# A change to a kernel

A Trainium2 kernel in Tile. Each change is traced through the code before it is run; then its result is given, and at the end why.

## The inputs

From the reference program:

~~~python
D_MODEL = 1024
BATCH = 1
SEQ = 1024
DEPTH = 1
DEC_BATCH = 8
DEC_SEQ = 4
PAST_LEN = 4096
PAGE_SIZE = 128
ATTN_WIDTH = D_MODEL // 2
HEAD_DIM = 64
N_HEADS = ATTN_WIDTH // HEAD_DIM
N_KV_HEADS = 2
GROUP = N_HEADS // N_KV_HEADS
KV_WIDTH = N_KV_HEADS * HEAD_DIM
WINDOW = 128
POOL_WIDTH = D_MODEL - ATTN_WIDTH
POOL_WINDOWS = (2, 4, 8, 16)
N_POOL_GROUPS = len(POOL_WINDOWS)
POOL_GROUP_WIDTH = POOL_WIDTH // N_POOL_GROUPS
POOL_STATE = max(POOL_WINDOWS) - 1
IN_WIDTH = ATTN_WIDTH + 2 * KV_WIDTH + POOL_WIDTH
MIX_WIDTH = ATTN_WIDTH + POOL_WIDTH
D_FF = ((8 * D_MODEL + 3 * 256 - 1) // (3 * 256)) * 256
PLE_DIM = 256
EPS = 1e-6
kernel_name = "hymba_pool_swa_sink_decoder_step"
_drawn_inputs = setup_inputs
def setup_inputs(seed: int = 0) -> dict:
    key = jax.random.key(seed)
    ks = jax.random.split(key, 24)
    f32 = jnp.float32
    def nrm(k, shape, scale):
        return jax.random.normal(k, shape, f32) * scale
    def gain(k, shape):
        return 1.0 + 0.1 * jax.random.normal(k, shape, f32)
    return {
        "x_prompt": nrm(ks[0], (BATCH, SEQ, D_MODEL), 1.0),
        "x_sample": nrm(ks[1], (DEC_BATCH, DEC_SEQ, D_MODEL), 1.0),
        "p_prompt": nrm(ks[2], (DEPTH, BATCH, SEQ, PLE_DIM), 1.0),
        "p_sample": nrm(ks[3], (DEPTH, DEC_BATCH, DEC_SEQ, PLE_DIM), 1.0),
        "cache_k": nrm(ks[4], (DEPTH, DEC_BATCH, WINDOW, N_KV_HEADS, HEAD_DIM), 1.0),
        "cache_v": nrm(ks[5], (DEPTH, DEC_BATCH, WINDOW, N_KV_HEADS, HEAD_DIM), 1.0),
        "state_pool": nrm(ks[6], (DEPTH, DEC_BATCH, POOL_STATE, POOL_WIDTH), 1.0),
        "norm_mix_pre": gain(ks[7], (DEPTH, D_MODEL)),
        "norm_mix_post": gain(ks[8], (DEPTH, D_MODEL)),
        "norm_ffn_pre": gain(ks[9], (DEPTH, D_MODEL)),
        "norm_ffn_post": gain(ks[10], (DEPTH, D_MODEL)),
        "w_in": nrm(ks[11], (DEPTH, D_MODEL, IN_WIDTH), D_MODEL ** -0.5),
        "w_out": nrm(ks[12], (DEPTH, MIX_WIDTH, D_MODEL), MIX_WIDTH ** -0.5),
        "attn_sinks": nrm(ks[13], (DEPTH, N_HEADS), 0.5),
        "w_pool": nrm(ks[14], (DEPTH, N_POOL_GROUPS, POOL_GROUP_WIDTH, POOL_GROUP_WIDTH), POOL_GROUP_WIDTH ** -0.5),
        "pool_scale": gain(ks[15], (DEPTH, POOL_WIDTH)),
        "w_gate": nrm(ks[16], (DEPTH, D_MODEL, D_FF), D_MODEL ** -0.5),
        "w_up": nrm(ks[17], (DEPTH, D_MODEL, D_FF), D_MODEL ** -0.5),
        "w_down": nrm(ks[18], (DEPTH, D_FF, D_MODEL), D_FF ** -0.5),
        "w_ple": nrm(ks[19], (DEPTH, PLE_DIM, D_MODEL), PLE_DIM ** -0.5),
        "w_ple_gate": nrm(ks[20], (DEPTH, D_MODEL, D_MODEL), D_MODEL ** -0.5),
    }
def setup_inputs(seed=0):
    import zlib
    import numpy as np
    out = dict(_drawn_inputs(seed))
    spreads = {}
    factors = {'attn_sinks': 8.0}
    for name, (base, spread) in spreads.items():
        noise = np.random.default_rng([zlib.crc32(name.encode()), seed]).standard_normal(out[name].shape)
        drawn = base * np.exp(spread * noise) if base else spread * noise
        out[name] = __import__('jax').numpy.asarray(drawn.astype(out[name].dtype))
    for name, factor in factors.items():
        out[name] = (out[name] * factor).astype(out[name].dtype)
    return out
~~~

## The kernel

This version passes the check below. Parts that the changes do not touch are left out, as marked.

~~~python
from contextlib import ExitStack
import numpy as np
import concourse.bass as bass
import concourse.tile as tile
from concourse import mybir
from concourse._compat import with_exitstack
from concourse.masks import make_identity
F32 = mybir.dt.float32
F32R = mybir.dt.float32r
AF = mybir.ActivationFunctionType
ALU = mybir.AluOpType
AX = mybir.AxisListType
P = 128
D = 1024
KC = D // P
SEQ = 1024
NDEC, DSEQ = 8, 4
T = SEQ + NDEC * DSEQ
G = 3
N = T // G
NS = (N,) * G
OFF = tuple(N * g for g in range(G + 1))
NX = N
TB = 3
WIN = 128
NB = SEQ // WIN
PW = (2, 4, 8, 16)
PST = 15
FFC = 22
REST = 2
PLE_DIRECT = 4
LEFT = FFC - 1
TRIPLES = 2 * LEFT // 3
W_LOOK = 6
BLOCKS = 9
DECODE = (
    (2, "C02", "P5", "-", "P2"),
    (1, "v15", "P1", "-", "P2"),
    (0, "v19", "P0", "+", "v15"),
    (0, "v28", "v15", "+", "P3"),
    (0, "C10", "v19", "+", "P3"),
# ... lines 42 to 51 left out
    (12, "v18", "v17", "-", "P9"),
    (13, "C21", "P13", "-", "v18"),
    (13, "C20", "v30", "-", "C21"),
    (14, "C11", "v18", "-", "P14"),
)
COPIED = (1, 5, 9, 11)
PRODUCTS = {"first": (0, 1, 2, 3, 4, 5, 9), "last": (6, 7, 8, 10, 11, 12, 13, 14)}
KEPT = ("C00", "P5", "P9")
EARLY_EMBED = 2
SIDE = (0, 1, 2)
PLE = 256
EPS = 1e-6
NEG = -1.0e30
UPRE = 16
UEXT = PST + DSEQ
ULEN = UPRE + SEQ + NDEC * UEXT
W_PAIRS = 4
W_RAW = 3
WARM = 9
A_SLOTS = 28
@with_exitstack
def trunk_kernel(
    ctx: ExitStack,
    tc: tile.TileContext,
    x,
    p,
# ... lines 78 to 85 left out
    w_pg,
    w_ple,
    gains,
    pscale,
# ... lines 90 to 105 left out
):
    nc = tc.nc
    te, ve, se, ge = nc.tensor, nc.vector, nc.scalar, nc.gpsimd
    cpool = ctx.enter_context(tc.tile_pool(name="cpool", bufs=1))
    apool = ctx.enter_context(tc.tile_pool(name="apool", bufs=1))
    top = ctx.enter_context(ExitStack())
    def open_pool(name, bufs=1):
        return top.enter_context(tc.tile_pool(name=name, bufs=bufs, reuse_waits="tile"))
    wpool, spool, fpool = open_pool("wpool"), open_pool("spool", 2), open_pool("fpool")
    psum = ctx.enter_context(tc.tile_pool(name="psum", bufs=8, space=bass.MemoryType.PSUM))
    dpool = ctx.enter_context(tc.tile_pool(name="dpool", bufs=1, space=bass.MemoryType.DRAM))
    cnt = [0]
    def nm(s):
        cnt[0] += 1
        return f"{s}{cnt[0]}"
    def act_tile(shape, dt=F32, s="a"):
        return apool.tile(shape, dt, tag="a", bufs=A_SLOTS, name=nm(s))
    def half(g, dt=F32, s="h"):
        return act_tile([P, 4, NS[g]], dt, s)
    pinned = [False]
    def mt(out, src):
        ins = te.transpose(out, src, ident)
        if pinned[0]:
            tc.keep_in_program_order(ins)
    def mm(*args, **kw):
        ins = te.matmul(*args, **kw)
        if pinned[0]:
            tc.keep_in_program_order(ins)
    def bank():
        return psum.tile([P, 512], F32, tag="b", name=nm("b"))
    def tmp(n, s="t", dt=F32):
        return spool.tile([P, n], dt, tag="tmp", bufs=tmps[0], name=nm(s), padded_shape=[P, NX])
    tmps = [6]
    def const(shape, src=None, s="c", dt=F32, pool=None):
        t = (pool or cpool).tile(shape, dt, name=nm(s))
        if src is not None:
            nc.scalar.dma_start(t, src)
        return t
# ... lines 144 to 163 left out
    def fix(ins):
        if fixed[0]:
            tc.keep_in_program_order(ins)
    def split(hi, lo, src, eng=ve):
        fix(se.copy(hi, src))
        fix(eng.tensor_tensor(lo, src, hi.bitcast(F32), op=ALU.subtract))
    raws, pairs = {}, {}
    def w_load(j):
        if j >= limit[0] or j in raws:
            return
        src, shape = plan[j]
        t = wpool.tile(shape, F32, tag="wr", bufs=W_RAW, name=nm("wr"))
        nc.sync.dma_start(t, src)
        raws[j] = t
    def w_tile(shape, s):
        return wpool.tile(shape, F32R, tag="wp", bufs=2 * W_PAIRS, name=nm(s))
    def w_split(j):
        if j >= limit[0] or j in pairs:
            return
        w_load(j)
        shape = plan[j][1]
        hi, lo = w_tile(shape, "wh"), w_tile(shape, "wl")
        split(hi, lo, raws[j])
        pairs[j] = (hi, lo)
    lazy = [False]
    def weights(j, ahead=W_PAIRS - 1):
        for i in range(j, j + (0 if lazy[0] else ahead) + 1):
            w_split(i)
            w_load(i + 1)
        return pairs[j]
    def add_plan(src, shape):
        plan.append((src, shape))
        return len(plan) - 1
    U0 = [add_plan(w_in[6 + c], [P, KC, P]) for c in range(4)]
    WK = add_plan(w_in[0], [P, KC, P])
    WV = add_plan(w_in[1], [P, KC, P])
    WQ = [add_plan(w_in[2 + c], [P, KC, P]) for c in range(4)]
    WOP = [add_plan(w_out_a[1, j], [P, 4, 256]) for j in range(2)]
    WOA, WO = [[], [], []], [[None] * 4, [None] * 4]
# ... lines 203 to 209 left out
    def gemm(ps, ops, start=True, stop=True):
        last = len(ops) - 1
        for i, (wh, wl, xh, xl) in enumerate(ops):
            mm(ps, wh, xh, start=start and i == 0, stop=False)
            mm(ps, wh, xl, start=False, stop=False)
            mm(ps, wl, xh, start=False, stop=stop and i == last)
    def ops8(w, xs):
        wh, wl = w
        return [
            (wh[:, k, :], wl[:, k, :], xs[k // 4][0][:, k % 4, :], xs[k // 4][1][:, k % 4, :])
            for k in range(KC)
        ]
    def rstd_first(acc):
# ... lines 223 to 227 left out
        sd = spool.tile([P, TB], F32, tag="sd", name=nm("sd"))
        fix(se.activation(sd, sm[:, :TB], AF.Sqrt, bias=epst, scale=1.0 / D))
        fix(ve.reciprocal(sd, sd))
        hl = spool.tile([P, 2, TB], F32R, tag="hl", name=nm("hl"))
# ... lines 232 to 248 left out
    def rstd_steps(acc, wait=14, keep=lambda ins: ins):
        w = acc.shape[1] // 4
        sm = bank()
        for j in range(4):
            mm(sm[32 * j : 32 * j + 32, :w], ones[:, :32], acc[:, j * w : (j + 1) * w], start=True, stop=True)
        t = act_tile([P, 2 * (TB * P + w)], F32R, "dg")
        dgs = [t[:, h * TB * P : h * TB * P + 4 * w] for h in range(2)]
        hl = t[:, 2 * TB * P :].rearrange("p (h k) -> p h k", h=2)
        sd = cpool.tile([P, w], F32, tag="sw", bufs=2, name=nm("sw"))
        keep(se.activation(sd, sm[:, :w], AF.Sqrt, bias=epst, scale=1.0 / D))
        keep(ve.reciprocal(sd, sd))
        keep(ve.tensor_copy(hl[:, 0], sd))
        keep(ve.tensor_tensor(hl[:, 1], sd, hl[:, 0].bitcast(F32), op=ALU.subtract))
        for h in range(2):
            part = hl[:, h].bitcast(F32).unsqueeze(1).to_broadcast([P, 4, w])
            leads = lead.unsqueeze(2).to_broadcast([P, 4, w])
            keep(ve.tensor_tensor(dgs[h].rearrange("p (i k) -> p i k", i=4), leads, part, op=ALU.mult))
        yield 6, wait
        ps = bank()
        for h in range(2):
            mm(ps[:, : 4 * w], ones_r, dgs[h], start=h == 0, stop=h == 1)
        return ps[:, : 4 * w]
    def acc_rows():
        t = act_tile([P, 4, NX], s="acc")
        return [t[:, g, : NS[g]] for g in range(G)]
    def sum_halves(sqs, acc, eng=ve):
        a, b = sqs
        fix(eng.tensor_tensor(a, a, b, op=ALU.add))
        fix(eng.tensor_tensor(a[:, 0:2, :], a[:, 0:2, :], a[:, 2:4, :], op=ALU.add))
        fix(eng.tensor_tensor(acc, a[:, 0, :], a[:, 1, :], op=ALU.add))
    def bc4(r):
        return r.unsqueeze(1).to_broadcast([P, 4, r.shape[1]])
    def load(dst, src):
        tc.keep_in_program_order(nc.sync.dma_start(dst, src))
    tc.keep_in_program_order(se.activation(const([P, 1]), epst, AF.Sqrt))
    warm = bank()
    for _ in range(WARM):
        te.matmul(warm[:, :P], ones, ones, start=True, stop=True)
    xr = {}
    def x_load(g, h, n=1):
        xr[g, h] = half(g, s="xr")
        for c in range(0, 4, 4 // n):
            cs = slice(c, c + 4 // n)
            k = slice(4 * h + c, 4 * h + c + 4 // n)
            load(xr[g, h][:, cs, :], x[:, k, OFF[g] : OFF[g + 1]])
    xs, acc1, r1 = [[None] * 2 for _ in range(G)], acc_rows(), [None] * G
    def x_low(g, h, *cs):
        hi, lo = xs[g][h]
        for c in cs:
            gc = gn[:, 0, 4 * h + c : 4 * h + c + 1]
            fix(
                ve.scalar_tensor_tensor(
                    lo[:, c, :], xr[g, h][:, c, :], gc, hi[:, c, :].bitcast(F32), op0=ALU.mult, op1=ALU.subtract
                )
            )
    def x_operand(g, h, lows=4):
        xs[g][h] = half(g, F32R), half(g, F32R)
        for c in range(4):
            gc = gn[:, 0, 4 * h + c : 4 * h + c + 1]
            fix(se.activation(xs[g][h][0][:, c, :], xr[g, h][:, c, :], AF.Identity, scale=gc))
            if c < lows:
                x_low(g, h, c)
    def x_squares(g, *hs):
        for h in hs:
            fix(se.activation(xr[g, h], xr[g, h], AF.Square))
    def x_sums(g):
        sum_halves([xr[g, h] for h in range(2)], acc1[g])
    def u_load(c, h):
        j = U0[c]
        if h == 0:
            shape = plan[j][1]
            raws[j] = act_tile(shape) if c == 3 else wpool.tile(shape, F32, tag="wr", bufs=W_RAW, name=nm("wr"))
        load(raws[j][:, 4 * h : 4 * h + 4, :], plan[j][0][:, 4 * h : 4 * h + 4, :])
    def u_split(c, h):
        j = U0[c]
        if h == 0:
            pairs[j] = w_tile(plan[j][1], "wh"), w_tile(plan[j][1], "wl")
        split(*(t[:, 4 * h : 4 * h + 4, :] for t in pairs[j]), raws[j][:, 4 * h : 4 * h + 4, :])
# ... lines 327 to 356 left out
        load(dst, src)
    wpl = wpool.tile([P, 4, P], F32, tag="wr", bufs=W_RAW, name="wpl")
    nc.sync.dma_start(wpl, w_pool)
    mixp, mixa = [None] * G, [None] * G
    def mix_tiles(g):
        return half(g, F32R, "mh"), half(g, F32R, "ml")
    wpl2 = fpool.tile([P, 2, 4, P], F32R, name=nm("wpl"))
    wplh, wpll = wpl2[:, 0], wpl2[:, 1]
    sts = fpool.tile([P, 8 * NDEC * PST + 4 * 16 + 4 * PST], F32, name=nm("sts"))
    n = 4 * NDEC * PST
    stt, pso = (sts[:, i * n : (i + 1) * n].rearrange("p (c b t) -> p c b t", c=4, t=PST) for i in range(2))
    pfx = sts[:, 2 * n : 2 * n + 64].rearrange("p (c t) -> p c t", c=4)
    ppo = sts[:, 2 * n + 64 :].rearrange("p (c t) -> p c t", c=4)
    nc.scalar.dma_start(pfx, pfix)
    nc.sync.dma_start(stt, st)
    def toks(a, g):
        lo, hi = UPRE + OFF[g], UPRE + min(SEQ, OFF[g + 1])
        parts = [(a[:, lo:hi], slice(0, hi - lo))]
        if hi - lo < NS[g]:
            d = a[:, UPRE + SEQ : ULEN].rearrange("p (b t) -> p b t", t=UEXT)
            parts.append((d[:, :, PST:], slice(hi - lo, NS[g])))
        return parts
    def like(a, v):
        return a.rearrange("p (b t) -> p b t", t=DSEQ) if len(v.shape) == 3 else a
    us, ups = [], {}
    for c in range(4):
        ue = act_tile([P, ULEN])
        ge.memset(ue[:, 0:UPRE], 0.0)
        us.append(ue)
    def u_decode(c):
        return us[c][:, UPRE + SEQ : ULEN].rearrange("p (b t) -> p b t", t=UEXT)
    def u_prod(c, g, h):
        if h == 0:
            ups[c, g] = bank()
        ps = ups[c, g][:, : NS[g]]
        wh, wl = pairs[U0[c]]
        xh, xl = xs[g][h]
        second, third = [(wh, xl), (wl, xh)][:: -1 if (c, g, h) == (0, 0, 0) else 1]
        for k in range(4):
            mm(ps, wh[:, 4 * h + k, :], xh[:, k, :], start=h == 0 and k == 0, stop=False)
            mm(ps, second[0][:, 4 * h + k, :], second[1][:, k, :], start=False, stop=False)
        for k in range(4):
            mm(ps, third[0][:, 4 * h + k, :], third[1][:, k, :], start=False, stop=h == 1 and k == 3)
    def u_evict(c, g):
        for v, cols in toks(us[c], g):
            fix(ve.tensor_tensor(v, like(ups[c, g][:, cols], v), like(r1[g][:, cols], v), op=ALU.mult))
    def u_norm(steps, g):
        try:
            next(steps)
        except StopIteration as e:
            fix(se.copy(acc1[g], e.value))
            r1[g] = acc1[g]
# ... lines 409 to 474 left out
    def u_mix(c):
        for g in range(G):
            ps = bank()
            hi, lo = mixp[g][0][:, c, :], mixp[g][1][:, c, :]
            gemm(ps[:, : NS[g]], [(wplh[:, c, :], wpll[:, c, :], hi, lo)])
            gc = psc[:, c : c + 1]
            se.activation(hi, ps[:, : NS[g]], AF.Identity, scale=gc)
            ve.scalar_tensor_tensor(lo, ps[:, : NS[g]], gc, hi.bitcast(F32), op0=ALU.mult, op1=ALU.subtract)
    qkv = []
    def project(i, j, g):
        ps = bank()
        gemm(ps[:, : NS[g]], ops8(weights(j), xs[g]))
        ve.tensor_tensor(qkv[i][:, OFF[g] : OFF[g + 1]], ps[:, : NS[g]], r1[g], op=ALU.mult)
    PROJ = [WK, WV, *WQ]
# ... lines 489 to 541 left out
    def softmax(*parts):
        scale = 0.125
        held = []
        for t, nh, sk, nsk in parts:
            mx = spool.tile([P, nh], F32, tag="mx", name=nm("mx"))
            fix(ve.tensor_reduce(mx, t, axis=AX.X, op=ALU.max))
            nmx = spool.tile([P, nh], F32, tag="nmx", name=nm("nmx"))
            fix(ve.scalar_tensor_tensor(nmx, mx, -scale, nsk, op0=ALU.mult, op1=ALU.min))
            es = spool.tile([P, nh], F32, tag="es", name=nm("es"))
# ... lines 551 to 553 left out
        for (t, nh, _, _), (nmx, es) in zip(parts, held):
            se.activation(es, es, AF.Exp)
            sm = spool.tile([P, nh], F32, tag="sm", name=nm("sm"))
# ... lines 557 to 561 left out
        for (t, nh, _, _), (_, es), sm in zip(parts, held, sums):
# ... lines 563 to 566 left out
    def m4(i):
        return am[:, i, :].unsqueeze(1).to_broadcast([P, 4, WIN])
    def v4(a):
        return a.rearrange("p (c k) -> p c k", k=WIN)
# ... lines 571 to 573 left out
        lo = b * WIN + WIN - nk
# ... lines 575 to 605 left out
    def weigh(t):
        for kv in range(2):
            hs = slice(4 * kv, 4 * kv + 4)
            softmax((t[:, hs, :], 4, skp[:, hs], nskp[:, hs]))
    def turned(b, t):
        ptc = act_tile([P, 8, WIN])
        ptp = act_tile([P, 8, WIN]) if b else None
        for kv in range(2):
            ps = bank()
            hs = slice(4 * kv, 4 * kv + 4)
            for c in range(4):
                mt(ps[:, c * P : (c + 1) * P], t[:, 4 * kv + c, :])
            fix(ve.tensor_tensor(ptc[:, hs, :], v4(ps), m4(2), op=ALU.mult))
            if b:
                fix(ve.tensor_tensor(ptp[:, hs, :], v4(ps), m4(3), op=ALU.mult))
        return ptc, ptp
# ... lines 622 to 642 left out
    NK = 2 * WIN + NDEC * DSEQ
# ... lines 644 to 656 left out
        for rows, ps in sides:
# ... lines 658 to 662 left out
    def dturned(t):
        pt = act_tile([P, 6, P])
        n = NDEC * DSEQ
        ps, pn = bank(), bank()
        for i in range(4):
            mt(ps[:, i * P : (i + 1) * P], t[:, i // 2, i % 2 * P : (i % 2 + 1) * P])
        for kv in range(2):
            mt(pn[:n, kv * P : (kv + 1) * P], t[:, kv, 2 * WIN :])
        se.copy(pt[:, 0:4, :], ps.rearrange("p (b c) -> p b c", c=P))
        se.copy(pt[:n, 4:6, :], pn[:n, : 2 * P].rearrange("p (b c) -> p b c", c=P))
        return pt
# ... lines 674 to 694 left out
    def out_pool(m, g):
        wh, wl = weights(WOP[m // 2], 1)
        cols = slice((m % 2) * P, (m % 2 + 1) * P)
        ps = bank()
        hi, lo = mixp[g]
        gemm(ps[:, : NS[g]], [(wh[:, k, cols], wl[:, k, cols], hi[:, k, :], lo[:, k, :]) for k in range(4)])
        se.copy(ys[g][0][:, m, :], ps[:, : NS[g]])
    acc = acc_rows()
    def squares_into(acc_g, src, first, eng=ve):
        if first:
            se.activation(acc_g, src, AF.Square)
        else:
            sq = tmp(src.shape[-1], "sq")
            se.activation(sq, src, AF.Square)
            eng.tensor_tensor(acc_g, acc_g, sq, op=ALU.add)
    def out_attn(m, g):
        wh, wl = weights(WOA[(g + 1) % 3][m // 2], 1)
        cols = slice((m % 2) * P, (m % 2 + 1) * P)
        ps = bank()
        hi, lo = mixa[g]
        gemm(ps[:, : NS[g]], [(wh[:, k, cols], wl[:, k, cols], hi[:, k, :], lo[:, k, :]) for k in range(4)])
        yv = ys[g][0][:, m, :]
        ve.tensor_tensor(yv, yv, ps[:, : NS[g]], op=ALU.add)
        squares_into(acc[g], yv, m == 0 and g != 1)
        se.activation(yv, yv, AF.Identity, scale=gn[:, 1, m : m + 1])
    def out_proj(m, g):
        w = weights(WO[g != 2][m], int(g == 2 and m < KC - 1))
        ps = bank()
        if ys[g][1] is None:
            ys[g][1] = half(g, s="y")
        ops = ops8(w, [mixa[g], mixp[g]])
        gemm(ps[:, : NS[g]], ops[:4], stop=False)
        if g != 2:
            turn(12)
        gemm(ps[:, : NS[g]], ops[4:], start=False)
        se.activation(ys[g][1][:, m - 4, :], ps[:, : NS[g]], AF.Identity, scale=gn[:, 1, m : m + 1])
        squares_into(acc[g], ps[:, : NS[g]], (m, g) == (4, 1))
# ... lines 732 to 736 left out
    def filler(n):
        for _ in range(n):
            if fill:
                f, *at = fill.pop(0)
                f(*at)
    order = [6, 7, 5, 0, 1, 2, 3, 4]
# ... lines 743 to 781 left out
    x1d = [[dpool.tile([P, 4, NS[g]], F32, name=nm("x1d")) for _ in range(2)] for g in range(G)]
# ... lines 783 to 785 left out
    def busy(n):
        dve[0] = max(dve[0], now[0]) + n
    def turn(n):
        now[0] += n
        for ch in sorted([ch for ch in chains if ch[2]] or chains, key=lambda ch: ch[3]):
            while ch in chains and max(ch[1], dve[0] if ch[3] else 0) <= now[0]:
                try:
                    load, wait = next(ch[0])
                except StopIteration:
                    chains.remove(ch)
                    break
                busy(load)
                ch[1] = dve[0] + wait
    def chain(steps, wait=0, alone=False, low=0):
        chains.append([steps, now[0] + wait, alone, low])
    def finish():
        while chains:
            ch = min(chains, key=lambda ch: ch[3])
            if next(ch[0], ch) is ch:
                chains.remove(ch)
    def until(ready):
        while not ready():
            ch = min(chains, key=lambda ch: ch[3])
            if next(ch[0], ch) is ch:
                chains.remove(ch)
    def flat(t):
        return t[0][0], t[0][1], t[1][0], t[1][1]
    def f_operand(src, g, eng=ve):
        hi, lo = half(g, F32R, "fh"), half(g, F32R, "fl")
        split(hi, lo, src, eng)
        return hi, lo
    def plus(out, a, b, eng=ve):
        eng.tensor_tensor(out, a, b, op=ALU.add)
    def minus(out, a, b, eng=ve):
        eng.tensor_tensor(out, a, b, op=ALU.subtract)
    HB = {}
    V = {}
    def f_parts(g):
        f0, f1 = ys[g]
# ... lines 825 to 837 left out
        (f0, f1), _, (f02, f12) = ys
# ... lines 839 to 841 left out
        HB[2] = f_operand(V["d"], 0)
# ... lines 843 to 845 left out
        HB[1] = f_operand(V["d"], 0)
# ... lines 847 to 849 left out
        HB[0] = f_operand(V["d"], 0)
# ... lines 851 to 854 left out
        HB[9] = f_operand(s9, 0)
        yield 10, 0
    def sums_last():
        while 9 not in HB:
            yield 0, 6
        (s, u), (f0, f1), (f02, f12) = ys
# ... lines 861 to 864 left out
        x = half(0, s="vx")
        minus(x, u, s)
        yield 10, 0
        HB[6] = f_operand(x, 0)
        yield 10, 0
        x = half(0, s="vx")
        plus(x, s, f12)
        yield 10, 0
        HB[7] = f_operand(x, 0)
        yield 10, 0
        plus(f12, u, f12)
        yield 10, 0
        HB[8] = f_operand(f12, 0)
        yield 10, 0
        minus(f0, f1, f0)
        yield 10, 0
        HB[10] = f_operand(s, 0)
        yield 10, 0
        plus(f02, s, f02)
        yield 10, 0
        HB[11] = f_operand(f02, 0)
        yield 10, 0
        plus(f02, f02, f0)
        yield 10, 0
        while not kept:
            yield 0, 6
        HB[12] = f_operand(f02, 0)
        yield 10, 0
        HB[14] = f_operand(f0, 0)
        yield 10, 0
    def ffn_steps(g):
        r = yield from rstd_steps(acc[g])
        for yh, xh in zip(ys[g], x1[g]):
            ve.tensor_tensor(yh, yh, bc4(r), op=ALU.mult)
            plus(xh, xh, yh)
            se.activation(yh, xh, AF.Square)
            yield 20, 0
        yield 0, 13
        sum_halves(ys[g], acc[g])
        yield 20, 6
        r = yield from rstd_steps(acc[g])
        for h in range(2):
            nc.sync.dma_start(x1d[g][h], x1[g][h])
            for c in range(4):
                k = 4 * h + c
                ve.scalar_tensor_tensor(
                    ys[g][h][:, c, :], x1[g][h][:, c, :], gn[:, 2, k : k + 1], r, op0=ALU.mult, op1=ALU.mult
                )
            yield 14, 0
        yield from f_parts(g)
    ed = [[dpool.tile([P, 4, N], F32, name=nm("ed")) for _ in range(2)] for g in range(G)]
    hid_d = [[dpool.tile([P, min(4, FFC - c), N], F32, name=nm("hd")) for c in range(0, FFC, 4)] for g in range(G)]
    pls = [None] * G
    praw = [None] * G
    def pl_split():
        for g in (2, 0, 1):
            split(*pls[g], praw[g], ge)
    def pl_load():
        for g in (2, 0, 1):
            pl = half(g, F32R, "pl")
            pls[g] = pl[:, 0:2, :], pl[:, 2:4, :]
            praw[g] = act_tile([P, 2, NS[g]])
            nc.sync.dma_start(praw[g], p[:, :, OFF[g] : OFF[g + 1]])
    pinned[0] = True
    chain(ffn_steps(2), 8, low=1)
    for g in (0, 1):
        for kind in ("attn", "proj")[:: 1 - 2 * g]:
            if (kind, g) == ("proj", 0):
                for m in range(4, KC):
                    weights(WO[1][m], 0)
                    busy(7.5)
            for m in range(4):
                if kind == "attn":
                    out_attn(m, g)
                    busy(5.5 + 7.5 * (m % 2))
# ... lines 940 to 942 left out
                turn(12)
        chain(ffn_steps(g), 14, low=2 * g)
        if g == 0:
            pl_load()
            pl_split()
    top.close()
    bpool, spool, wpool = open_pool("bpool"), open_pool("spool1", 2), open_pool("wpool1")
    tmps[0] = 11
    LOADS, WALK, made = [], [], [0]
    def walk(kind, n, srcs):
        WALK.append((kind, len(LOADS), len(srcs)))
        LOADS.extend(srcs)
        made[0] += n
        return made[0] - n
    def by_halves(w):
        return [w[:, 0:4, :], w[:, 4:8, :]]
    def walk_direct(*ws):
        srcs = [b for w in ws for b in by_halves(w)]
        return walk("direct", len(srcs), srcs)
    def walk_rest(i):
        return walk("direct", REST, [w_dl[i][:, c, :] for c in range(REST)])
    def triple_rows(t):
        c = 3 * (t // 2)
        return ((c + 2, 0), (c + 2, 1), (c + 1, 1)) if t % 2 else ((c, 0), (c, 1), (c + 1, 0))
    def products(kind, t):
        return (3, 4, 5, 2, 1, 0, 9) if (kind, t) == ("first", 0) else PRODUCTS[kind]
    def walk_triple(t, kind):
        order = {"first": ((0, 0), (1, 0), (0, 1), (1, 1)) if t == 0 else ((1, 1), (0, 0), (1, 0), (0, 1)), "last": ((0, 1), (2, 1), (0, 0), (2, 0), (1, 0), (1, 1))}[kind]
        rows = [by_halves(w_gu[r]) for r in triple_rows(t)]
        return walk(kind, len(PRODUCTS[kind]), [rows[i][j] for i, j in order])
    def walk_seven(a1, a2):
        return walk("seven", 7, [*by_halves(a1), by_halves(a2)[1], by_halves(a2)[0]])
    def walk_ab(m):
        return walk_direct(w_dn4[0, m % 4, m // 4], w_dn4[1, m % 4, m // 4])
    EM = [walk("direct", EARLY_EMBED, [w_ple[i] for i in range(EARLY_EMBED)])]
    L0 = walk_direct(w_gu[LEFT, 0], w_gu[LEFT, 1])
    L2 = walk_direct(w_gu[LEFT, 0], w_gu[LEFT, 1])
    TR = {("first", t): walk_triple(t, "first") for t in range(TRIPLES)}
    L1 = walk_direct(w_gu[LEFT, 0], w_gu[LEFT, 1])
    TR.update({("last", t): walk_triple(t, "last") for t in range(TRIPLES)})
    EM.append(walk("direct", 4 - EARLY_EMBED, [w_ple[i] for i in range(EARLY_EMBED, 4)]))
    DN = [[walk_seven(*w_dn4[s][j]) for j in range(4)] for s in range(2)]
    CD = [[], []]
    for i in range(2):
        CD[0].append((walk_rest(i), [walk_direct(w_dn2[j, i]) for j in range(2)]))
    AB = [walk_ab(m) for m in range(KC)]
    for i in range(2):
        CD[1].append((walk_rest(i), [walk_direct(w_dn2[j, i]) for j in range(2)]))
    PD = [walk_direct(w_pg[m]) for m in range(PLE_DIRECT)]
    PG = {i: walk_seven(w_pg[2 * i], w_pg[2 * i + 1]) for i in range(PLE_DIRECT // 2, KC // 2)}
    LATE = [walk_direct(w_pg[m]) for m in range(KC)]
    blocks = []
    def block():
        return bpool.tile([P, 512], F32, tag="wb", bufs=BLOCKS, name=nm("wb"))
    can = [0]
    def free(n):
        can[0] += n
        for src in LOADS[len(blocks) : can[0]]:
            t = block()
            nc.sync.dma_start(t if len(src.shape) == 2 else t.rearrange("p (c m) -> p c m", m=src.shape[2]), src)
            blocks.append(t)
    AW = []
    def a_out(src):
        t = wpool.tile([P, 2, 512], F32R, tag="wp", bufs=W_LOOK + 2, name=nm("wp"))
        split(t[:, 0], t[:, 1], src)
        busy(4.5)
        AW.append(t)
    def a_first(blocks, leading):
        def fresh(f, a, b):
            x = block()
            f(x, a, b, ge)
            a_out(x)
        def plain():
            fresh(plus, a00, a10)
            yield
            fresh(plus, a01, a11)
            yield
            fresh(plus, a00, a01)
        def by_a11(*order):
            for f in order:
                f()
                yield
        lower = lambda: fresh(minus, a00, a11)
        if leading:
            a00, a10, a01, a11 = blocks
            yield from plain()
            free(1)
            yield
            yield from by_a11(lambda: a_out(a00), lower)
            free(1)
            a_out(a11)
            yield
        else:
            a11, a00, a10, a01 = blocks
            yield from by_a11(lambda: a_out(a11), lower, lambda: a_out(a00))
            yield from plain()
            free(2)
            yield
        fresh(plus, a10, a11)
        free(2)
        yield
    def a_last(a01, a21, a00, a20, a10, a11):
        minus(a01, a01, a21, ge)
        a_out(a01)
        yield
        plus(a00, a00, a01, ge)
        a_out(a00)
        free(1)
        yield
        a_out(a21)
        yield
        minus(a00, a00, a20, ge)
        a_out(a00)
        free(1)
        yield
        a_out(a20)
        yield
        plus(a10, a10, a20, ge)
        free(1)
        plus(a11, a11, a10, ge)
        a_out(a11)
        yield
        plus(a21, a21, a11, ge)
        a_out(a21)
        free(2)
        yield
        a_out(a10)
        free(1)
        yield
    def a_seven(a11, a12, a22, a21):
        a_out(a11)
        yield
        a_out(a12)
        yield
        a_out(a22)
        yield
        minus(a21, a11, a21, ge)
        minus(a22, a22, a21, ge)
        a_out(a22)
        yield
        a_out(a21)
        free(1)
        yield
        plus(a11, a11, a22, ge)
        a_out(a11)
        free(1)
        yield
        minus(a12, a12, a22, ge)
        a_out(a12)
        free(2)
        yield
    def a_walk():
        free(BLOCKS)
        kind_at = [""]
        for (kind, b, n), (then, *_) in zip(WALK, [*WALK[1:], ("",)]):
            if kind == "direct":
                for i in range(n):
                    a_out(blocks[b + i])
                    free(0 if then == "first" and i == n - 1 else 1)
                    yield
            elif kind == "first":
                yield from a_first(blocks[b : b + n], kind_at[0] != "first")
                kind_at[0] = kind
                free(0 if then == "first" else 1)
            elif kind == "last":
                yield from a_last(*blocks[b : b + n])
            else:
                yield from a_seven(*blocks[b : b + n])
    walker = a_walk()
    def a_need(k, upto=None):
        want = k + 1 + W_LOOK if upto is None else upto
        while len(AW) < want:
            if next(walker, walker) is walker:
                break
        return AW[k]
    def in_fours(t):
        return tuple(t[:, i].rearrange("p (c m) -> p c m", m=P) for i in range(2))
    def ops4(w, x):
        return [(w[0][:, k, :], w[1][:, k, :], x[0][:, k, :], x[1][:, k, :]) for k in range(4)]
    def hid_store(c, g, t):
        nc.sync.dma_start(hid_d[g][c // 4][:, c % 4, :], t)
    def left(g, at):
        until(lambda: fs[g] is not None)
        ps = direct(at, fs[g])[:, :N]
        sl = tmp(N, "sl")
        se.activation(sl, ps, AF.Silu)
        ps = direct(at + 2, fs[g])[:, :N]
        ve.tensor_tensor(sl, sl, ps, op=ALU.mult)
        busy(2.8)
        hid_store(LEFT, g, sl)
    def embeds(i):
        t = a_need(EM[0] + i if i < EARLY_EMBED else EM[1] + i - EARLY_EMBED)
        wh, wl = (t[:, h].rearrange("p (k m) -> p k m", k=2) for h in range(2))
        for r in range(2):
            m = 2 * i + r
            cols = slice(r * P, (r + 1) * P)
            for g in (2, 0, 1):
                ph, pl = pls[g]
                ps = bank()
                gemm(ps[:, :N], [(wh[:, k, cols], wl[:, k, cols], ph[:, k, :], pl[:, k, :]) for k in range(2)])
                turn(6)
                e = tmp(N, "e")
                se.copy(e, ps[:, :N])
                nc.sync.dma_start(ed[g][m // 4][:, m % 4, :], e)
    st_d = [dpool.tile([P, len(KEPT), N], F32, name=nm("st")) for _ in range(TRIPLES)]
    gates, ups = {}, {}
    def row_done(at, g, c, eng):
        c_, up = at
        at = c_, g
        if up:
            ups[at] = c
        else:
            sl = tmp(N, "sl")
            se.activation(sl, c, AF.Silu)
            gates[at] = sl
        if at in gates and at in ups:
            sl, u = gates.pop(at), ups.pop(at)
            eng.tensor_tensor(sl, sl, u, op=ALU.mult)
            hid_store(*at, sl)
    kept = {}
    def kept_load(t):
        kept[t] = act_tile([P, len(KEPT), N], s="kp")
        nc.sync.dma_start(kept[t], st_d[t])
    def triple(kind, t):
        rows = triple_rows(t)
        val = {}
        if kind == "last":
            if t + 1 < TRIPLES:
                kept_load(t + 1)
            for i, name in enumerate(KEPT):
                val[name] = kept[t][:, i, :]
        own = set()
        order = products(kind, t)
        todo = [d for d in DECODE if d[0] in order]
        for i, q in enumerate(order):
            until(lambda: q in HB)
            w = in_fours(a_need(TR[kind, t] + i))
            ps = bank()
            gemm(ps[:, :N], ops4(w, HB[q]))
            turn(12)
            if (kind, t, i) == ("first", TRIPLES - 1, 2):
                kept_load(0)
            name = f"P{q}"
            if q in COPIED:
                val[name] = tmp(N, "pc")
                own.add(name)
                se.copy(val[name], ps[:, :N])
            else:
                val[name] = ps[:, :N]
            if name in KEPT and kind == "first":
                nc.sync.dma_start(st_d[t][:, KEPT.index(name), :], val[name])
            for d in list(todo):
                _, out, a, op, b = d
                if not (a in val and b in val):
                    continue
                todo.remove(d)
                later = {v for e in todo for v in e[2::2]} | (set(KEPT) if kind == "first" else set())
                over = [v for v in (a, b) if v in own and v not in later]
                to = val[over[0]] if over else tmp(N, out)
                (plus if op == "+" else minus)(to, val[a], val[b])
                busy(2.8)
                val[out] = to
                if out[0] != "C":
                    own.add(out)
                if out[0] == "C":
                    if out in KEPT:
                        nc.sync.dma_start(st_d[t][:, KEPT.index(out), :], to)
                    row_done(rows[int(out[1])], SIDE[int(out[2])], to, ve if kind == "first" else ge)
    def product(w, x):
        ps = bank()
        gemm(ps[:, :N], ops4(w, x))
        turn(12)
        return ps[:, :N]
    def direct(at, xs2, ps=None, start=True, stop=True):
        ps = bank() if ps is None else ps
        for h in range(2):
            gemm(ps[:, :N], ops4(in_fours(a_need(at + h)), xs2[h]), start and h == 0, stop and h == 1)
            turn(12)
        return ps
    def add(out, a, ps):
        ve.tensor_tensor(out, a, ps, op=ALU.add)
        busy(2.8)
    def seven(base, x7, done):
        def prod(i, x):
            return product(in_fours(a_need(base + i)), x7[x])
        p1 = tmp(N, "p1")
        se.copy(p1, prod(0, "B11"))
        c11 = tmp(N, "c11")
        add(c11, p1, prod(1, "B21"))
        done("C11", c11)
# ... lines 1233 to 1245 left out
    h7, hidf = {}, {}
    def h_load(s):
        for g in (0, 1):
            hidf[g] = [half(g, s="hf") for _ in range(2)]
            for k in range(2):
                nc.sync.dma_start(hidf[g][k], hid_d[g][2 * s + k])
    nxt = {}
    def h_operand(name, src):
        nxt[name] = f_operand(src, 0)
    def h_ahead():
        (b11, b21), (b12, b22) = hidf[0], hidf[1]
        h_operand("B11", b11)
        yield 10, 0
        minus(b11, b12, b11)
        yield 10, 0
        v = half(0, s="hv")
        minus(v, b22, b11)
        yield 10, 0
        h_operand("B21", b21)
        yield 10, 0
        minus(b21, b21, v)
        yield 10, 0
        minus(b12, b22, b12)
        hidf["v"] = v
        yield 10, 0
    def h_steps():
        (b11, b21), (b12, b22) = hidf[0], hidf[1]
        for name, src in (("T4", b21), ("T2", hidf["v"]), ("T3", b12), ("T1", b11), ("B22", b22)):
            h_operand(name, src)
            yield 10, 0
# ... lines 1276 to 1292 left out
    def combine():
        for a, b in ((2, 1), (1, 6), (7, 1), (1, 5), (1, 3), (4, 7), (7, 5)):
            ve.tensor_tensor(accp[a], accp[a], accp[b], op=ALU.add)
            busy(9.6)
            yield
        os_[0] = [accp[2], accp[4]]
        os_[1] = [accp[1], accp[7]]
    hid = {}
    raw = {}
    def hid_load(g, blk):
        raw[g, blk] = act_tile([P, hid_d[g][blk].shape[1], N], s="hr")
        nc.sync.dma_start(raw[g, blk], hid_d[g][blk])
    def hid_op(g, blk):
        if (g, blk) not in raw:
            hid_load(g, blk)
        src = raw[g, blk]
        if src.shape[1] == 4:
            hid[g, blk] = f_operand(src, g)
        else:
            t = act_tile([P, 2, src.shape[1], N], F32R, "hq")
            split(t[:, 0], t[:, 1], src)
            hid[g, blk] = t[:, 0], t[:, 1]
    def hid_steps(gs, blks):
        for g in gs:
            for blk in blks:
                hid_op(g, blk)
                yield 10, 10
    acc3 = []
    def do_ab(m):
        ps = direct(AB[m], [hid[2, k] for k in range(2)], stop=False)
        direct(AB[m] + 2, [hid[2, 2 + k] for k in range(2)], ps, start=False)
        if os_[2] is None:
            os_[2] = [half(2, s="o") for _ in range(2)]
        se.copy(os_[2][m // 4][:, m % 4, :], ps[:, :N])
    def o_done(g, m, ps):
        o = os_[g][m // 4][:, m % 4, :]
        add(o, o, ps[:, :N])
        if not acc3:
            acc3.extend(acc_rows())
        squares_into(acc3[g], o, m == 0)
        busy(2.8)
    pend = []
    def do_cd(i, gs, walk, ready=iter(())):
        at, js = walk[i]
        ws = [in_fours(a_need(at + c, at + 6)) for c in range(REST)]
# ... lines 1338 to 1361 left out
    x2d = [[dpool.tile([P, 4, NS[g]], F32, name=nm("x2d")) for _ in range(2)] for g in range(2)]
    def t_sum(name, b7, c0, c1, to):
        (b11, b21), (b12, b22) = c0, c1
        o11, o21, o12, o22 = to
        out, a, b = {
            "T1": (o11, b12, b11),
            "T3": (o12, b22, b12),
            "T2": (o22, b22, o11),
            "T4": (o21, b21, o22),
        }[name]
        minus(out, a, b)
        b7[name] = f_operand(out, 0)
# ... lines 1374 to 1392 left out
    def pair_operand(g, h, xh):
        nc.sync.dma_start(x2d[g][h], xh)
        if (g, h) != (1, 0):
            x27[f"B{h + 1}{g + 1}"] = f_operand(xh, g)
    def pair_steps():
        for g in (0, 1):
            yield from x2_steps(g, pair_operand)
    def t_steps():
        for name in ("T1", "T2", "T4", "T3"):
            t_sum(name, x27, x2[0], x2[1], flat(os_))
            yield 20, 0
        chain(one_steps())
    def one_steps():
        x2s[2] = []
        yield from x2_steps(2, lambda g, h, xh: x2s[2].append(f_operand(xh, g)))
    def out_put(sg, em, xm, m, g):
        ve.tensor_tensor(sg, sg, em, op=ALU.mult)
        busy(2.8)
        yo = tmp(N, "yo")
        plus(yo, sg, xm, ge)
        nc.sync.dma_start(y_o[:, m, OFF[g] : OFF[g + 1]], yo)
    xm, em = [None] * G, [None] * G
    def em_load(g, h):
        em[g] = half(g, s="em")
        nc.sync.dma_start(em[g], ed[g][h])
    def xe_load(h):
        for g in (0, 1):
            xm[g] = half(g, s="xm")
            nc.sync.dma_start(xm[g], x2d[g][h])
            em_load(g, h)
    def do_ple_direct(m):
        if m % 4 == 0:
            xe_load(m // 4)
        for g in (0, 1):
            sg = tmp(N, "sg")
            ps = direct(PD[m], [x27[f"B{h + 1}{g + 1}"] for h in range(2)])
            se.activation(sg, ps[:, :N], AF.Sigmoid)
            out_put(sg, em[g][:, m % 4, :], xm[g][:, m % 4, :], m, g)
    def do_ple_pair(i, items):
        if i % 2 == 0:
            xe_load(i // 2)
        def done(which, c):
            r, g = (int(a) - 1 for a in which[1:])
            m = 2 * i + r
            se.activation(c, c, AF.Sigmoid)
            out_put(c, em[g][:, m % 4, :], xm[g][:, m % 4, :], m, g)
        seven(items, x27, done)
    def do_ple_one(m):
        if m % 4 == 0:
            em_load(2, m // 4)
        sg = tmp(N, "sg")
        se.activation(sg, direct(LATE[m], x2s[2])[:, :N], AF.Sigmoid)
        out_put(sg, em[2][:, m % 4, :], x2[2][m // 4][:, m % 4, :], m, 2)
    def embed_steps():
        pl_load()
        yield 0, 12
        pl_split()
    for i in range(EARLY_EMBED):
        embeds(i)
    left(0, L0)
    left(2, L2)
    for t in range(TRIPLES):
        triple("first", t)
    left(1, L1)
    for t in range(TRIPLES):
        if t == TRIPLES - 5:
            h_load(0)
            chain(h_ahead(), 48, low=1)
        if t == TRIPLES - 1 and EARLY_EMBED < 4:
            chain(embed_steps(), 48)
        triple("last", t)
    finish()
    h7.update(nxt)
    chain(h_steps())
    for i in range(EARLY_EMBED, 4):
        embeds(i)
    finish()
    h7.update(nxt)
    for j in range(4):
        if j == 0:
            nxt = {}
        if j == 1:
            h_load(1)
            chain(h_ahead(), 48, low=1)
        if j == 3:
            finish()
        do_dn_pair(0, j, DN[0][j], h_steps() if j == 3 else ())
    h7.update(nxt)
    for j in range(4):
        if j == 2:
# ... lines 1483 to 1485 left out
        if j == 3:
            chain(hid_steps((0, 1), (4, 5)), 24)
        do_dn_pair(1, j, DN[1][j])
    finish()
    ready = combine()
    chain(hid_steps((2,), range(4)), 60)
# ... lines 1492 to 1514 left out
_OUTS = [
# ... lines 1516 to 1524 left out
def _layout(i):
# ... lines 1526 to 1545 left out
    out = {
# ... lines 1547 to 1561 left out
        "sink_d": np.tile(np.repeat(sinks.reshape(2, 4).T, 8, axis=0), (4, 1)),
# ... lines 1563 to 1570 left out
def kernel(**inputs):
# ... lines 1572 to 1575 left out
    for name, a in _layout(inputs).items():
        arrays[f"in_{name}_dram"] = a
        args.append(nc.dram_tensor(f"in_{name}_dram", a.shape, mybir.dt.from_np(a.dtype), kind="ExternalInput").ap())
    for name, shape in _OUTS:
        args.append(nc.dram_tensor(f"out_{name}_dram", shape, F32, kind="ExternalOutput").ap())
# ... lines 1581 to 1597 left out
~~~

## The check

Each version is built for the chip and then run in the instruction-level simulator with its race detector on. The run must end, and the outputs must be finite and agree with the reference within bounds. A version can fail by a data race, a semaphore race, a deadlock, NaN or inf, wrong values, a read of memory that it has not written, or a refusal by the build. The simulator fills memory that was never written with NaN and refuses most reads of bytes that still belong to an earlier tile. Tile gives a tile its slot at its first write; tiles of one tag take their slots in the order in which the code first writes them, while other ready work may be reordered; a deadlock over slots is found when the kernel is built. The race detector takes semaphore waits and drains, with what follows from them, as order. Queue order serves between TensorE's matmuls and transposes, except in the row-tile case below; on another engine it does not order a compute instruction's write after an earlier compute instruction's read, whatever the distance. It also counts as data races, when nothing orders them, two engines on one PSUM bank and 32-partition quadrant, reads included; two matmuls from different row tiles of one tiling mode into one bank and quadrant; and two Pool instructions in which different Q7 cores both read or both write the same 16 partitions, the cores being counted from each operand's start partition. A wait on an engine's compute instruction covers its earlier compute instructions. Most reads of SBUF or PSUM bytes last written under another tensor's name are refused, padding included.

## Change 1, to the kernel above

~~~diff
--- before.py
+++ after.py
@@ -31,8 +31,9 @@
 PLE_DIRECT = 4
 LEFT = FFC - 1
 TRIPLES = 2 * LEFT // 3
-W_LOOK = 6
-BLOCKS = 9
+W_LOOK = 4
+BLOCKS = 7
+SPLIT = 3
 DECODE = (
     (2, "C02", "P5", "-", "P2"),
     (1, "v15", "P1", "-", "P2"),
@@ -55,9 +56,8 @@
     (14, "C11", "v18", "-", "P14"),
 )
 COPIED = (1, 5, 9, 11)
-PRODUCTS = {"first": (0, 1, 2, 3, 4, 5, 9), "last": (6, 7, 8, 10, 11, 12, 13, 14)}
+PRODUCTS = {"first": (0, 1, 2, 3, 4, 5, 9), "last": (6, 7, 8, 10, 11, 12, 13, 14), "full": tuple(range(15))}
 KEPT = ("C00", "P5", "P9")
-EARLY_EMBED = 2
 SIDE = (0, 1, 2)
 PLE = 256
 EPS = 1e-6
@@ -68,7 +68,7 @@
 W_PAIRS = 4
 W_RAW = 3
 WARM = 9
-A_SLOTS = 28
+A_SLOTS = 30
 @with_exitstack
 def trunk_kernel(
     ctx: ExitStack,
@@ -360,9 +360,9 @@
     mixp, mixa = [None] * G, [None] * G
     def mix_tiles(g):
         return half(g, F32R, "mh"), half(g, F32R, "ml")
-    wpl2 = fpool.tile([P, 2, 4, P], F32R, name=nm("wpl"))
+    wpl2 = act_tile([P, 2, 4, P], F32R)
     wplh, wpll = wpl2[:, 0], wpl2[:, 1]
-    sts = fpool.tile([P, 8 * NDEC * PST + 4 * 16 + 4 * PST], F32, name=nm("sts"))
+    sts = act_tile([P, 8 * NDEC * PST + 4 * 16 + 4 * PST])
     n = 4 * NDEC * PST
     stt, pso = (sts[:, i * n : (i + 1) * n].rearrange("p (c b t) -> p c b t", c=4, t=PST) for i in range(2))
     pfx = sts[:, 2 * n : 2 * n + 64].rearrange("p (c t) -> p c t", c=4)
@@ -886,12 +886,16 @@
         yield 10, 0
         plus(f02, f02, f0)
         yield 10, 0
-        while not kept:
-            yield 0, 6
         HB[12] = f_operand(f02, 0)
-        yield 10, 0
-        HB[14] = f_operand(f0, 0)
-        yield 10, 0
+        ts = [tmp(N, "vt") for _ in range(4)]
+        for c in range(4):
+            se.copy(ts[c], f0[:, c, :])
+        yield 10, 0
+        hi, lo = half(0, F32R, "fh"), half(0, F32R, "fl")
+        for c in range(4):
+            split(hi[:, c, :], lo[:, c, :], ts[c])
+        HB[14] = hi, lo
+        yield 12, 0
     def ffn_steps(g):
         r = yield from rstd_steps(acc[g])
         for yh, xh in zip(ys[g], x1[g]):
@@ -967,20 +971,20 @@
     def products(kind, t):
         return (3, 4, 5, 2, 1, 0, 9) if (kind, t) == ("first", 0) else PRODUCTS[kind]
     def walk_triple(t, kind):
-        order = {"first": ((0, 0), (1, 0), (0, 1), (1, 1)) if t == 0 else ((1, 1), (0, 0), (1, 0), (0, 1)), "last": ((0, 1), (2, 1), (0, 0), (2, 0), (1, 0), (1, 1))}[kind]
+        order = {"first": ((0, 0), (1, 0), (0, 1), (1, 1)) if t == 0 else ((1, 1), (0, 0), (1, 0), (0, 1)), "last": ((0, 1), (2, 1), (0, 0), (2, 0), (1, 0), (1, 1)), "full": ((1, 1), (0, 0), (1, 0), (0, 1), (2, 1), (2, 0))}[kind]
         rows = [by_halves(w_gu[r]) for r in triple_rows(t)]
         return walk(kind, len(PRODUCTS[kind]), [rows[i][j] for i, j in order])
     def walk_seven(a1, a2):
         return walk("seven", 7, [*by_halves(a1), by_halves(a2)[1], by_halves(a2)[0]])
     def walk_ab(m):
         return walk_direct(w_dn4[0, m % 4, m // 4], w_dn4[1, m % 4, m // 4])
-    EM = [walk("direct", EARLY_EMBED, [w_ple[i] for i in range(EARLY_EMBED)])]
+    EM = walk("direct", 4, [w_ple[i] for i in range(4)])
     L0 = walk_direct(w_gu[LEFT, 0], w_gu[LEFT, 1])
     L2 = walk_direct(w_gu[LEFT, 0], w_gu[LEFT, 1])
-    TR = {("first", t): walk_triple(t, "first") for t in range(TRIPLES)}
+    TR = {("first", t): walk_triple(t, "first") for t in range(SPLIT)}
     L1 = walk_direct(w_gu[LEFT, 0], w_gu[LEFT, 1])
-    TR.update({("last", t): walk_triple(t, "last") for t in range(TRIPLES)})
-    EM.append(walk("direct", 4 - EARLY_EMBED, [w_ple[i] for i in range(EARLY_EMBED, 4)]))
+    TR.update({("full", t): walk_triple(t, "full") for t in range(SPLIT, TRIPLES)})
+    TR.update({("last", t): walk_triple(t, "last") for t in range(SPLIT)})
     DN = [[walk_seven(*w_dn4[s][j]) for j in range(4)] for s in range(2)]
     CD = [[], []]
     for i in range(2):
@@ -1041,7 +1045,23 @@
         fresh(plus, a10, a11)
         free(2)
         yield
-    def a_last(a01, a21, a00, a20, a10, a11):
+    def a_full(a11, a00, a10, a01, a21, a20):
+        def fresh(f, a, b):
+            x = block()
+            f(x, a, b, ge)
+            a_out(x)
+        a_out(a11)
+        yield
+        fresh(minus, a00, a11)
+        yield
+        a_out(a00)
+        yield
+        fresh(plus, a00, a10)
+        yield
+        fresh(plus, a01, a11)
+        yield
+        fresh(plus, a00, a01)
+        yield
         minus(a01, a01, a21, ge)
         a_out(a01)
         yield
@@ -1050,6 +1070,8 @@
         free(1)
         yield
         a_out(a21)
+        yield
+        fresh(plus, a10, a11)
         yield
         minus(a00, a00, a20, ge)
         a_out(a00)
@@ -1069,6 +1091,34 @@
         a_out(a10)
         free(1)
         yield
+    def a_last(a01, a21, a00, a20, a10, a11):
+        minus(a01, a01, a21, ge)
+        a_out(a01)
+        yield
+        plus(a00, a00, a01, ge)
+        a_out(a00)
+        free(1)
+        yield
+        a_out(a21)
+        yield
+        minus(a00, a00, a20, ge)
+        a_out(a00)
+        free(1)
+        yield
+        a_out(a20)
+        yield
+        plus(a10, a10, a20, ge)
+        free(1)
+        plus(a11, a11, a10, ge)
+        a_out(a11)
+        yield
+        plus(a21, a21, a11, ge)
+        a_out(a21)
+        free(2)
+        yield
+        a_out(a10)
+        free(1)
+        yield
     def a_seven(a11, a12, a22, a21):
         a_out(a11)
         yield
@@ -1094,16 +1144,20 @@
     def a_walk():
         free(BLOCKS)
         kind_at = [""]
+        fresh = "first", "full"
         for (kind, b, n), (then, *_) in zip(WALK, [*WALK[1:], ("",)]):
             if kind == "direct":
                 for i in range(n):
                     a_out(blocks[b + i])
-                    free(0 if then == "first" and i == n - 1 else 1)
+                    free(0 if then in fresh and i == n - 1 else 1)
                     yield
-            elif kind == "first":
-                yield from a_first(blocks[b : b + n], kind_at[0] != "first")
+            elif kind in fresh:
+                if kind == "full":
+                    yield from a_full(*blocks[b : b + n])
+                else:
+                    yield from a_first(blocks[b : b + n], kind_at[0] != "first")
                 kind_at[0] = kind
-                free(0 if then == "first" else 1)
+                free(0 if then in fresh else 1)
             elif kind == "last":
                 yield from a_last(*blocks[b : b + n])
             else:
@@ -1131,7 +1185,7 @@
         busy(2.8)
         hid_store(LEFT, g, sl)
     def embeds(i):
-        t = a_need(EM[0] + i if i < EARLY_EMBED else EM[1] + i - EARLY_EMBED)
+        t = a_need(EM + i)
         wh, wl = (t[:, h].rearrange("p (k m) -> p k m", k=2) for h in range(2))
         for r in range(2):
             m = 2 * i + r
@@ -1167,7 +1221,7 @@
         rows = triple_rows(t)
         val = {}
         if kind == "last":
-            if t + 1 < TRIPLES:
+            if t + 1 < SPLIT:
                 kept_load(t + 1)
             for i, name in enumerate(KEPT):
                 val[name] = kept[t][:, i, :]
@@ -1180,10 +1234,11 @@
             ps = bank()
             gemm(ps[:, :N], ops4(w, HB[q]))
             turn(12)
-            if (kind, t, i) == ("first", TRIPLES - 1, 2):
+            if (kind, t, i) == ("full", TRIPLES - 1, 9):
                 kept_load(0)
+                h_load(0)
             name = f"P{q}"
-            if q in COPIED:
+            if q in COPIED and (kind, q) != ("full", 9):
                 val[name] = tmp(N, "pc")
                 own.add(name)
                 se.copy(val[name], ps[:, :N])
@@ -1207,7 +1262,7 @@
                 if out[0] == "C":
                     if out in KEPT:
                         nc.sync.dma_start(st_d[t][:, KEPT.index(out), :], to)
-                    row_done(rows[int(out[1])], SIDE[int(out[2])], to, ve if kind == "first" else ge)
+                    row_done(rows[int(out[1])], SIDE[int(out[2])], to, ve)
     def product(w, x):
         ps = bank()
         gemm(ps[:, :N], ops4(w, x))
@@ -1443,29 +1498,21 @@
         sg = tmp(N, "sg")
         se.activation(sg, direct(LATE[m], x2s[2])[:, :N], AF.Sigmoid)
         out_put(sg, em[2][:, m % 4, :], x2[2][m // 4][:, m % 4, :], m, 2)
-    def embed_steps():
-        pl_load()
-        yield 0, 12
-        pl_split()
-    for i in range(EARLY_EMBED):
+    def h_all():
+        yield from h_ahead()
+        yield from h_steps()
+    for i in range(4):
         embeds(i)
     left(0, L0)
     left(2, L2)
-    for t in range(TRIPLES):
+    for t in range(SPLIT):
         triple("first", t)
     left(1, L1)
-    for t in range(TRIPLES):
-        if t == TRIPLES - 5:
-            h_load(0)
-            chain(h_ahead(), 48, low=1)
-        if t == TRIPLES - 1 and EARLY_EMBED < 4:
-            chain(embed_steps(), 48)
+    for t in range(SPLIT, TRIPLES):
+        triple("full", t)
+    chain(h_all(), 12, low=1)
+    for t in range(SPLIT):
         triple("last", t)
-    finish()
-    h7.update(nxt)
-    chain(h_steps())
-    for i in range(EARLY_EMBED, 4):
-        embeds(i)
     finish()
     h7.update(nxt)
     for j in range(4):
~~~

### Trace

1. Hunks in order.
 - Constants: `W_LOOK` 6→4 (tag "wp" 8→6 tiles), `BLOCKS` 9→7 (tag "wb"), `SPLIT = 3`, a "full" product list of 15, `EARLY_EMBED` gone, `A_SLOTS` 28→30.
 - `wpl2` and `sts` move from fpool to tag "a".
 - `sums_last`: the wait on `kept` goes; `HB[14]` is split from four "vt" tiles of tag "tmp".
 - The walk: "full" block order, one `EM`, `TR` as first 0..2, full 3..13, last 0..2.
 - `a_full` is new; `a_last` is restated.
 - `a_walk`: the free rule covers "full". `embeds` indexes `EM + i`.
 - `triple`: `kept_load` bound, loads at ("full", 13, 9) with `h_load(0)` added, P9 not copied in "full", and `row_done` on VectorE.
 - Driver: four embeds first, then left, first ×3, left(1), full ×11, `h_all` chained, last ×3.

2. Do the `a_full` outputs match products 0..14? The argument order (a11, a00, a10, a01, a21, a20) equals rows (1,1),(0,0),(1,0),(0,1),(2,1),(2,0). Outputs: a11; a00−a11; a00; a00+a10; a01+a11; a00+a01; a01−a21; a00+a01'; a21; a10+a11; a00'−a20; a20; a11+a10'; a21+a11'; a10'. Positions 0–5 and 9 equal the non-leading `a_first`; the other eight equal `a_last` in order. The sum a10+a11 is taken before a10 changes. There are 15 outputs, and `made` grows by 15.

3. Do seven blocks suffice? `free(7)` at the start, and every direct item keeps 7 outstanding. The last item before "first" or "full" frees 0, leaving 6 loaded and one slot for a fresh block. Full triple: 6 loads live; after a01's last use `free(1)`; then a11, a00, a10, a21, a20 plus 1 new load plus the fresh a10+a11 make 7. Later frees 1, 1, 2, 1 bring the total to 6. Middle triples t=4..12 repeat with 6. After t=13 `then` is "last", `free(1)` gives 7, and `a_last` frees 6 without fresh blocks. `a_seven` frees 4 for 4 loads. This closes on counts.

4. "wp": `want = k + 1 + W_LOOK` keeps k..k+4, five tiles, plus one draining: 6 slots. In `do_cd`, `a_need(at + c, at + 6)` makes at..at+5, exactly 6. The body of `do_cd` is partly left out and is not guessed at.

5. Space. Tag "a" slots are 4·352·4 = 5632 bytes, so +11264. The second phase loses 2·4096 + 2·2048 = 12288, a net −1024. The first phase loses 4096 + 4352 = 8448 from fpool (`sts` padded to a multiple of 32 bytes), a net +2816. The first-phase total cannot be formed, since fpool and cpool contents are partly left out. `sts` (4336 bytes) and `wpl2` (4096) both fit a slot.

6. Tag "a" in the full triples: 15 operands × 2 = 30 tiles, all 30 slots. At `HB[12]`: 26 + f0 + f02 + 2 = 30. Then f02 goes, leaving 28 + f0. The copies into "vt" let f0 go, and `HB[14]` makes 30. The "pl" tiles end with the four embeds, issued before left(0). If fs[1] has tiles of its own, left(1)'s matmuls do not depend on `HB[14]`, so that wait can end. The four "vt" of 11 "tmp" slots cannot be weighed fully: part of DECODE is left out.

7. P9 uncopied in "full": `val["P9"]` stays in its PSUM bank. The visible use is `(12, "v18", "v17", "-", "P9")`, so that bank is held over products 10, 11 and 12. VectorE takes at most one tensor input from PSUM (the Trainium skill, PSUM page). v17 starts with "v", so it is a "tmp" tile in SBUF; other readers of P9 are not shown. `row_done` on VectorE instead of Pool has SBUF operands and is legal.

8. `kept_load(0)` at ("full", 13, 9): `st_d[0]` was written in `triple("first", 0)`, since KEPT names are stored there. `kept_load(t + 1)` for t = 0, 1 reads `st_d[1]` and `st_d[2]`, also written. Full triples also store to their `st_d` when C00 decodes, which is harmless.

9. `h_load(0)` at the same point is a moved read. It does, for g in (0, 1) and k in (0, 1), `nc.sync.dma_start(hidf[g][k], hid_d[g][2 * s + k])`, so with s = 0 it reads `hid_d[0][0]`, `hid_d[0][1]`, `hid_d[1][0]`, `hid_d[1][1]`, hidden rows 0..7. Who has written them by then? The only writer is `hid_store(c, g, t)`, called from `left` (row 21) and from `row_done` once both gate and up of (c, g) exist.

10. Trips by hand. `triple_rows(0)` = ((0,0),(0,1),(1,0)). Row (0, g=1) needs C01 and C11. DECODE gives `(14, "C11", "v18", "-", "P14")`, so it needs product 14. "first" holds (0..5, 9) and (3,4,5,2,1,0,9) for t=0: no 14. So `hid_d[1][0][:, 0, :]` is stored only in `triple("last", 0)`. Triple 1 = ((2,0),(2,1),(1,1)): row 2 needs its C11, row 1 needs C21, which needs P13. Triple 2 = ((3,0),(3,1),(4,0)): row 3 needs C11, and the gate of row 4 needs C21. Thus rows 0..3 of g=1, all of `hid_d[1][0]`, and row 4 of `hid_d[1][1]` are written only in last 0..2. For g=0, C20 needs C21 too, so rows 1 and 4 are missing as well.

11. Is the load perhaps issued after those stores? `triple("full", 13)` runs in `for t in range(SPLIT, TRIPLES)`, and `for t in range(SPLIT): triple("last", t)` follows. Dependencies come from trace order, so the stores are made to follow the read, not precede it. In the old code `h_load(0)` stood at t = TRIPLES − 5 = 9 of the last loop, with rows 0..11 complete from triples 0..7. No later line reloads s = 0: `h_load(1)` at j == 1 takes blocks 2 and 3. So `h_all` makes its operands from blocks with bytes never written.

12. Does a slot cycle come first at build? The last phase keeps 16 operand tiles and leaves 14. hidf 4, v, kept 2, B11 and B21 make 11. T4 and T2 each take 2 and return 1, giving 13. kept(2) enters as kept(0) goes. T3 onwards can wait for a kept tile or for t=2's operands, and nothing those matmuls need stands behind it. No cycle appears on the printed lines.

13. Weighing: the block and weight walks are consistent, and space is open but moderate. The certain fault on every schedule is the read of `hid_d[1][0]` ahead of its only writers. It should surface as a read of unwritten memory, since that DRAM tile has no first write before the load. A weaker alternative is that its NaN fill is reported only as a non-finite value.

Verdict before the run: it reads memory that it has not written, or goes out of bounds (chance of passing: 4 in 100).

### Result

The version produced NaN or inf.

~~~text
NonfiniteError: hd401_2591 has 45056 nan elements, 25%
~~~

## Trying a fix

Steps 9 to 11 found it. `hd401_2591` is likely `hid_d[0][0]`, the first block that `h_load(0)` loads: 45056 = 128 × 352, one row of four, namely row 1, whose C20 waits for P13. The split triples must own rows that `h_load(0)` does not read.

~~~diff
--- before.py
+++ after.py
@@ -967,4 +967,5 @@
         return walk("direct", REST, [w_dl[i][:, c, :] for c in range(REST)])
     def triple_rows(t):
+        t = (t + TRIPLES - SPLIT) % TRIPLES
         c = 3 * (t // 2)
         return ((c + 2, 0), (c + 2, 1), (c + 1, 1)) if t % 2 else ((c, 0), (c, 1), (c + 1, 0))
~~~

Positions 0 to 2 now hold rows 16 to 20, and the full triples finish rows 0 to 15 before the load. Walk, block and tag "a" counts stay. Row 16 spans positions 0 and 13, so its values from `("full", 13)` hold "tmp" slots until `("last", 0)`, where row 4 held its own through the full triples before. A fault hidden behind the NaN remains the main risk. Chance of passing: 72 in 100.

The patched version passed the check.

The run confirms that no NaN is left and that the remapped split builds with the change's constants (not run on a chip). It cures the fault and gives up nothing. "The split triples must own rows" is too strong, since `h_load(0)`, with the `h_all` chain that reads its tiles, placed after the last triples would also put the stores first (not run). "finish rows 0 to 15 before the load" is false: row 15 needs product 14 of `("full", TRIPLES - 1)`, so only rows 0 to 14 are complete.

## Why change 1 failed

The deciding rule comes from the code and from how Tile orders accesses: dependencies follow trace order, so a `hid_store` traced after the load cannot come before it. Before the change, `h_load(0)` stood at t = `TRIPLES - 5` of the last loop, after the stores of rows 0 to 7. By the code, a chip would load leftover DRAM bytes for the missing rows and compute wrong down products from them, though the hidden rows stored later are right (not run).

The trace in hindsight. The cause was right, but the kind forecast was not: a refused read was forecast, and NaN was reported. Steps 9 to 11 decided it.

Step 13 is false in "It should surface as a read of unwritten memory": it surfaced as `NonfiniteError`, the alternative that the step ranked weaker. Its "read of `hid_d[1][0]`" is a real fault, but with four rows missing it does not fit 25%.

Steps 4 to 7 left `do_cd`, first-phase space, the tiles of fs[1] and part of DECODE open. The patched version keeps the change's constants, the moved `wpl2` and `sts`, the four "vt" tiles and the uncopied P9, and it passed, so none of these was a fault there.

To carry over. When a loop over tiles is split into passes and a DRAM reload is moved, list which rows each pass completes and confirm that every row of the reloaded block is stored before the load in trace order. Where DRAM bytes were never written, this simulator may report NaN with a fraction that gives how many rows of the tile are missing.
